# A change to a kernel

A Trainium2 kernel in Tile. Each change is traced through the code before it is run; then its result is given, and at the end why.

## The inputs

From the reference program:

~~~python
D_MODEL = 1024
BATCH = 1
SEQ = 512
DEPTH = 2
CHUNK = 64
Q_BLOCK = 128
EPS = 1e-6
ROPE_THETA = 10000.0
SB_HEAD_DIM = 64
SB_WIDTH = D_MODEL // 2
SB_HEADS = SB_WIDTH // SB_HEAD_DIM
DF_HEAD_DIM = 64
DF_WIDTH = D_MODEL - SB_WIDTH
DF_HEADS = DF_WIDTH // (2 * DF_HEAD_DIM)
MIX_WIDTH = SB_WIDTH + DF_WIDTH
PROJ_WIDTH = 3 * SB_WIDTH + 3 * DF_WIDTH
D_FF = 4 * D_MODEL
kernel_name = "hybrid_stickbreak_diffattn_sqrelu"
_drawn_inputs = setup_inputs
def setup_inputs(seed: int = 0) -> dict:
    key = jax.random.key(seed)
    ks = jax.random.split(key, 14)
    f32 = jnp.float32
    out_scale = (2.0 * DEPTH) ** -0.5
    x = jax.random.normal(ks[0], (BATCH, SEQ, D_MODEL), f32)
    w_in = jax.random.normal(ks[1], (DEPTH, D_MODEL, PROJ_WIDTH), f32) * D_MODEL ** -0.5
    w_o = jax.random.normal(ks[2], (DEPTH, MIX_WIDTH, D_MODEL), f32) * (MIX_WIDTH ** -0.5) * out_scale
    attn_norm = 1.0 + 0.02 * jax.random.normal(ks[3], (DEPTH, D_MODEL), f32)
    subln_norm = 1.0 + 0.02 * jax.random.normal(ks[4], (DEPTH, 2 * DF_HEAD_DIM), f32)
    lam_q1 = 0.1 * jax.random.normal(ks[5], (DEPTH, DF_HEAD_DIM), f32)
    lam_k1 = 0.1 * jax.random.normal(ks[6], (DEPTH, DF_HEAD_DIM), f32)
    lam_q2 = 0.1 * jax.random.normal(ks[7], (DEPTH, DF_HEAD_DIM), f32)
    lam_k2 = 0.1 * jax.random.normal(ks[8], (DEPTH, DF_HEAD_DIM), f32)
    mlp_norm = 1.0 + 0.02 * jax.random.normal(ks[9], (DEPTH, D_MODEL), f32)
    w_ff1 = jax.random.normal(ks[10], (DEPTH, D_MODEL, D_FF), f32) * D_MODEL ** -0.5
    w_ff2 = jax.random.normal(ks[11], (DEPTH, D_FF, D_MODEL), f32) * (D_FF ** -0.5) * out_scale
    final_norm = 1.0 + 0.02 * jax.random.normal(ks[12], (D_MODEL,), f32)
    return {"x": x, "w_in": w_in, "w_o": w_o, "attn_norm": attn_norm,
            "subln_norm": subln_norm, "lam_q1": lam_q1, "lam_k1": lam_k1,
            "lam_q2": lam_q2, "lam_k2": lam_k2, "mlp_norm": mlp_norm,
            "w_ff1": w_ff1, "w_ff2": w_ff2, "final_norm": final_norm}
def setup_inputs(seed=0):
    import zlib
    import numpy as np
    out = dict(_drawn_inputs(seed))
    spreads = {}
    factors = {'attn_norm': 4.3, 'subln_norm': 8.0, 'mlp_norm': 3.566, 'final_norm': 2.888}
    for name, (base, spread) in spreads.items():
        noise = np.random.default_rng([zlib.crc32(name.encode()), seed]).standard_normal(out[name].shape)
        drawn = base * np.exp(spread * noise) if base else spread * noise
        out[name] = __import__('jax').numpy.asarray(drawn.astype(out[name].dtype))
    for name, factor in factors.items():
        out[name] = (out[name] * factor).astype(out[name].dtype)
    return out
~~~

## The kernel

This version passes the check below. Parts that the changes do not touch are left out, as marked.

~~~python
import math
from contextlib import ExitStack
import concourse.bass as bass
import concourse.tile as tile
from concourse import mybir
from concourse.masks import make_identity
from concourse._compat import with_exitstack
F32 = mybir.dt.float32
F32R = mybir.dt.float32r
BF16 = mybir.dt.bfloat16
AF = mybir.ActivationFunctionType
ALU = mybir.AluOpType
AX = mybir.AxisListType
PSUM = bass.MemoryType.PSUM
P = 128
S = 512
D = 1024
L = 2
FF = 4096
KC = D // P
FC = FF // P
GROUPS = 4
GP = FC // GROUPS // 2
EPS = 1e-6
SCALE = 0.125
NEG = -1.0e30
MMC = 0.000422
ORDER = ("d0", "w0", "d1", "d2", "d3", "s0", "u0", "s1", "s2", "s3", "u2")
LAG2, LAG3, KSB = 2, 3, 8
MTB = 1
TB = 6
WARM = 8
RA, RB = (24, 26), (32, 31)
MAN = ()
APART = (("s", 0, 1), ("s", 3, 0), ("s", 3, 1))
_CTX = {}
ASIDE, PAD = 16, 64
BACK, SWAP, HALF, FINE = "back", "swap", "half", "fine"
FIRST_TURNS = [(BACK, a, b) for a in (0, 16, 32, 48) for b in (0, 16, 32, 48)]
FIRST_TURNS += [(BACK, a, b) for a, b in (
    (8, 8), (8, 24), (24, 8), (24, 24), (40, 40), (56, 56), (0, 8), (8, 16), (16, 8), (0, 24), (24, 16))]
FIRST_TURNS += [(w, a, b) for w in (SWAP, HALF, FINE) for a, b in ((0, 0), (0, 16), (16, 16), (16, 32), (16, 0))]
SECOND_TURNS = ((None, 0, 0), (None, 16, 16), (None, 0, 16), (BACK, 0, 0), (BACK, 16, 16), (HALF, 0, 0), (SWAP, 0, 0), (None, 32, 32))
DLY_R, DLY_D, DLY_S, DLY_Q = 3.5, 10.2, 9.0, 6.0
TAIL, ATT, DENSE, CAP = 6.0, 53.0, 145.0, 0.1
FORMS = ("11", "x3", "x2", "21", "x1", "x4", "22")
FORMS2 = ("11", "x3", "21", "x2", "x1", "x4", "22")
SIDE = {"11": 0, "x4": 1, "21": 2, "x1": 3, "x3": 4, "x2": 5, "22": 6}
HOME = {"11": 0, "x1": 0, "x3": 1, "x2": 1, "x4": 1, "22": 2, "21": 2}
CHAIN = {"11": "X", "x2": "X", "x1": "X", "22": "X", "x3": "V", "x4": "V", "21": "Y"}
SUMS = {"11": (1, 0), "x3": (0, 1), "x2": (0, 0), "21": (1, 0), "x1": (0, 1), "x4": (0, 0), "22": (1, 1)}
QUADS = ("11", "12", "22", "21")
SBQ, SBK, SBV, DFQ, DFK, DFV = (i * 512 for i in range(6))
def _unit_list():
    units = []
    def qk(l, cq, ck, b):
        units.append(("p", l, cq + b * P))
        units.append(("p", l, ck + b * P))
    for l in range(L):
        for item in ORDER:
            b = int(item[1])
            if item[0] == "d":
                units.append(("x", l, b, 0))
                units.append(("x", l, b, 1))
            elif item[0] == "s":
                qk(l, SBQ, SBK, b)
            elif item[0] == "w":
                units.extend(("w", l, part) for part in range(4))
            else:
                units.extend(("v", l, SBV + b * P, half) for half in range(2))
        for half in (1, 0):
            for j in range(4):
                units.append(("o", l, half, j))
        for g in range(GROUPS):
            if g == 0:
                units.extend(("1", l, f) for f in range(2 * GP))
            else:
                units.extend(("s", l, g, j, form) for j in range(2) for form in FORMS)
            for form in FORMS2:
                for c in range(GP // 2):
                    units.append(("f", l, g, form, c))
    return units
_UNITS = _unit_list()
def _turn_of(u):
    l, g = u[1], u[2]
    if u[0] == "s":
        n = ((l * 3 + g - 1) * 2 + u[3]) * 7 + FORMS.index(u[4])
        return FIRST_TURNS[n // 2]
    return SECOND_TURNS[l * GROUPS + g]
_INDEX = {u: i for i, u in enumerate(_UNITS)}
_RING = [i for i, u in enumerate(_UNITS) if u[0] not in "fs"]
_SLOT = {u: n for n, u in enumerate(_RING)}
_QUAD = [(l, g, q, c) for l in range(L) for g in range(GROUPS) for c in range(GP // 2) for q in QUADS]
_FIRST = [(l, g, j, q) for l in range(L) for g in range(1, GROUPS) for j in range(2) for q in QUADS]
class _Weights:
    def __init__(self, nc, dram, rawp, splp):
        self.nc, self.dram, self.rawp = nc, dram, rawp
        self.loaded = self.split = self.used = self.turn = 0
        self.raw, self.tiles, self.home, self.then = {}, {}, {}, {}
        self.depth = 3
        self.limit = len(_RING) // L
        self.eager = False
        self.pools = [splp]
        self.owner = {}
        self.rest_of = {}
    def load(self, n):
        while self.loaded < min(n, self.limit):
            i = _RING[self.loaded]
            t = self.rawp.tile([P, 1024], F32, tag="raw", name=f"raw{i}")
            self.nc.sync.dma_start(t, self.dram[self.loaded])
            self.raw[i] = t
            self.loaded += 1
    def round(self, o, src):
        if self.eager:
            return self.nc.vector.tensor_copy(o, src)
        return self.nc.scalar.activation(o, src, AF.Copy)
    def split_part(self, i, a, b):
        nc = self.nc
        if i not in self.tiles and i in self.home:
            self.tiles[i] = self.home[i]
        if i not in self.tiles:
            k = self.spot(i)
            self.owner[k] = i
            self.turn = k + 1
            kind = _UNITS[i][0]
            a, b_ = (0, _turn_of(_UNITS[i])[2]) if kind in "fs" else (0, ASIDE) if kind == "v" else (0, 0)
            hi, lo = (
                self.pools[k // 2].tile([P, 1024 + PAD], F32R, tag=f"w{n}", name=f"w{n}{i}")[:, at : at + 1024]
                for n, at in (("hi", a), ("lo", b_)))
            self.tiles[i] = (hi, lo)
        hi, lo = self.tiles[i]
        raw = self.first if (i, b) == (0, P) else self.raw[i]
        h = self.round(hi[:, a:b], raw[:, a:b])
        self.last = h, nc.vector.tensor_tensor(
            out=lo[:, a:b], in0=raw[:, a:b], in1=hi[:, a:b].bitcast(F32), op=ALU.subtract)
    def spot(self, i):
        n = 2 * len(self.pools) if _UNITS[i][0] in "1fs" else 2
        return self.turn % n if self.turn < n else 0
    def do_split(self, n, ahead=None):
        while self.split < min(n, len(_UNITS)):
            i = self.split
            kind = _UNITS[i][0]
            if ahead is not None and i > ahead and self.owner.get(self.spot(i), -1) >= ahead:
                break
            if kind not in "fs":
                self.load(_SLOT[i] + 1)
            self.split_part(i, 0, 1024)
            self.rest_of[i] = self.last[1]
            self.split += 1
            if kind not in "fs":
                self.load(_SLOT[i] + self.depth)
            for fn in self.then.pop(i, ()):
                fn()
    def next(self, kind, alone=False):
        i = self.used
        assert _UNITS[i][0] in kind
        self.used += 1
        if i > 0 and not alone:
            self.do_split(i + 2 * len(self.pools), i)
        return self.tiles.pop(i)
@with_exitstack
def trunk(ctx, tc, opened, xT, w, w2, w1, gfin, lamv, cos, sin, out):
    nc = tc.nc
    cp = ctx.enter_context(tc.tile_pool(name="cp", bufs=1))
    wraw = ctx.enter_context(tc.tile_pool(name="wraw", bufs=3))
    wspl = ctx.enter_context(tc.tile_pool(name="wspl", bufs=2))
    ps = ctx.enter_context(tc.tile_pool(name="ps", bufs=2, space=PSUM))
    dp = ctx.enter_context(tc.tile_pool(name="dp", bufs=1, space=bass.MemoryType.DRAM))
    banks = {"t": 2, "mm": 2, "s": 3, "o": 1}
    turn = [0]
    ring = [0]
    def bank(tag, name):
        if tag == "any":
            tag = ("mm", "s", "s", "mm", "s")[turn[0] % 5]
            turn[0] += 1
        ring[0] += tag == "s"
        return ps.tile([P, 512], F32, tag=tag, name=name, bufs=banks[tag])
    if MAN:
        ctx.enter_context(tc.manual_schedule(engines={getattr(mybir.EngineType, e) for e in MAN}))
    W = _Weights(nc, w, wraw, wspl)
    cp.tile([P, 32], F32, tag="lead", name="lead")
    begin = cp.tile([P, 192], F32, tag="begin", name="begin")
    g_all, W.first = begin[:, 0:64], begin[:, 64:192]
    x = cp.tile([P, KC, S], F32, tag="x", name="x")
    h_hi = cp.tile([P, KC, S], F32R, tag="h_hi", name="h_hi")
    h_lo = cp.tile([P, KC, S], F32R, tag="h_lo", name="h_lo")
    norms = cp.tile([P, 2, S], F32, tag="norms", name="norms")
    ssq, rbc = norms[:, 0, :], norms[:, 1, :]
    waves = cp.tile([P, 2, S], F32, tag="waves", name="waves")
    cos_t, sin_t = waves[:, 0, :], waves[:, 1, :]
    edge = cp.tile([P, S], F32, tag="edge", name="edge")
    ident = edge[:, 384:512]
    small = cp.tile([P, 64], F32, tag="small", name="small")
    lam_sm = small[:, 0:4].rearrange("p (l m) -> p l m", l=L)
    lam_ex = small[:, 4:8].rearrange("p (l m) -> p l m", l=L)
    raws = [wraw.tile([P, 1024], F32, tag="raw", name=f"raw{i}") for i in range(2)]
    nc.scalar.dma_start(begin, opened)
    nc.scalar.dma_start(raws[0][:, P : 4 * P], w[0][:, P : 4 * P])
    for c in range(KC):
        nc.sync.dma_start(x[:, c, :], xT[c])
        if c % 2 == 0:
            for i in range(c < 4, 2):
                nc.sync.dma_start(raws[i][:, c * P : (c + 2) * P], w[i][:, c * P : (c + 2) * P])
    W.raw = dict(enumerate(raws))
    W.loaded = 2
    W.load(3)
    make_identity(nc, ident)
    mhalf = small[:, 8:12]
    nc.vector.memset(mhalf, -0.5)
    nc.gpsimd.memset(edge[:, 0:384], 0.0)
    prime = small[:, 12:13]
    nc.scalar.activation(prime, mhalf[:, 0:1], AF.Exp)
    zeros = edge.bitcast(BF16)
    pw = bank("t", "warm")
    for _ in range(WARM):
        nc.tensor.matmul(pw, zeros[:, 0:128], zeros[:, 128:640], start=True, stop=True)
    def gcol(which, l, c):
        i = {"attn": l * 8, "mlp": 16 + l * 8, "final": 32, "sub": 40 + l}[which] + c
        return g_all[:, i : i + 1]
    nlam = small[:, 16:18]
    gsub = small[:, 20:22]
    rcol = small[:, 24:28]
    ms = small[:, 28:32]
    mean = small[:, 32:36]
    r2 = small[:, 36:40]
    fin = small[:, 40:64]
    def split(hi, lo, src):
        a = nc.scalar.activation(hi, src, AF.Copy)
        nc.vector.tensor_tensor(out=lo, in0=src, in1=hi.bitcast(F32), op=ALU.subtract)
        return a
    def split_less(hi, lo, src):
        a = nc.scalar.activation(hi, src, AF.Copy, scale=-1.0)
        nc.vector.scalar_tensor_tensor(
            out=lo, in0=src, scalar=-1.0, in1=hi.bitcast(F32), op0=ALU.mult, op1=ALU.subtract)
        return a
    def make_h(c, g):
        a = nc.scalar.activation(h_hi[:, c, :], x[:, c, :], AF.Copy, scale=g)
        return a, nc.vector.scalar_tensor_tensor(
            out=h_lo[:, c, :], in0=x[:, c, :], scalar=g, in1=h_hi[:, c, :].bitcast(F32),
            op0=ALU.mult, op1=ALU.subtract)
    def add_sq(c, first, sqt, eng=nc.gpsimd):
        if first:
            return nc.scalar.activation(ssq, x[:, c, :], AF.Square), None
        sq = sqt("sq")
        s = nc.scalar.activation(sq, x[:, c, :], AF.Square)
        return s, eng.tensor_tensor(out=ssq, in0=ssq, in1=sq, op=ALU.add)
    def behind(a, b):
        tc.add_manual_dep(a.ins, b.ins.name, mybir.DependencyInfo(
            mybir.DependencyClass.NoSync, mybir.DependencyReason.DATA), reason="order")
    W.behind = behind
    def rms_a(src, inv_n, col, name, floor=None, last=None):
        pt = bank("t" if floor is None else "s", "rs_" + name)
        for j in range(4):
            turned = nc.tensor.transpose(pt[:, j * P : (j + 1) * P], src[:, j * P : (j + 1) * P], ident)
            if last is not None:
                behind(turned, last)
        nc.vector.tensor_reduce(out=ms, in_=pt.rearrange("p (j f) -> p j f", j=4), axis=AX.X, op=ALU.add)
        if floor is None:
            nc.vector.tensor_scalar(out=ms, in0=ms, scalar1=inv_n, scalar2=EPS, op0=ALU.mult, op1=ALU.add)
        else:
            nc.vector.scalar_tensor_tensor(
                out=ms, in0=ms, scalar=inv_n, in1=floor, op0=ALU.mult, op1=ALU.add)
        nc.gpsimd.tensor_tensor(out=col, in0=ms, in1=mhalf, op=ALU.pow)
    def rms_square(src, name):
        pt = bank("t", "rs_" + name)
        for j in range(4):
            nc.tensor.transpose(pt[:, j * P : (j + 1) * P], src[:, j * P : (j + 1) * P], ident)
        nc.vector.tensor_reduce(out=mean, in_=pt.rearrange("p (j f) -> p j f", j=4), axis=AX.X, op=ALU.add)
        nc.vector.tensor_scalar(out=mean, in0=mean, scalar1=1.0 / D, scalar2=EPS, op0=ALU.mult, op1=ALU.add)
        nc.vector.reciprocal(r2, mean)
    def rms_b(bc, name, col, tag="t"):
        pt = bank(tag, "rb_" + name)
        for j in range(4):
            nc.tensor.transpose(pt[:, j * P : (j + 1) * P], col[:, j : j + 1].to_broadcast([P, P]), ident)
        nc.scalar.copy(bc, pt)
    def walked(t, way):
        n = t.shape[-1]
        if way == BACK:
            return t.rearrange("p (a b) -> p a b", b=32)[:, ::-1, :]
        if way == SWAP:
            return t.rearrange("p (a b c) -> p a b c", b=2, c=32)[:, :, ::-1, :]
        if way == HALF:
            return t.rearrange("p (a b c) -> p a b c", b=4, c=32)[:, :, ::-1, :]
        return t.rearrange("p (a b c) -> p a b c", b=2, c=16)[:, :, ::-1, :]
    def three(pt, a, b, first, last, goes_on=False, way=None):
        ah, al = a
        bh, bl = b
        if way:
            pt, bh, bl = (walked(e, way) for e in (pt, bh, bl))
        return (
            nc.tensor.matmul(pt, ah, bh, start=first, stop=False, skip_group_check=goes_on),
            nc.tensor.matmul(pt, ah, bl, start=False, stop=False, skip_group_check=goes_on),
            nc.tensor.matmul(pt, al, bh, start=False, stop=last, skip_group_check=goes_on))
    def hpair(c):
        return h_hi[:, c, :], h_lo[:, c, :]
    def wpair(u, c, n=P):
        return u[0][:, c * n : (c + 1) * n], u[1][:, c * n : (c + 1) * n]
    def block(name, tag="mm"):
        pt = bank(tag, name)
        u = W.next("px" if name[0] == "p" else "1")
        for c in range(KC):
            three(pt, wpair(u, c), hpair(c), c == 0, c == KC - 1)
            yield pt if c == KC - 1 else None
    def constants(a2):
        nc.sync.dma_start(cos_t, cos)
        nc.sync.dma_start(sin_t, sin)
        lam_in = a2.tile([P, L * 4 * 64], F32, tag="t", name="lam_in", bufs=TB)
        nc.sync.dma_start(lam_in, lamv.partition_broadcast(P))
        lam4 = lam_in.rearrange("p (l j d) -> p l j d", l=L, j=4)
        lam_pr = a2.tile([P, L, 2, 128], F32, tag="t", name="lam_pr", bufs=TB)[:, :, :, 0:64]
        for l in range(L):
            for m in range(2):
                nc.vector.tensor_mul(lam_pr[:, l, m, :], lam4[:, l, 2 * m, :], lam4[:, l, 2 * m + 1, :])
                nc.vector.tensor_reduce(out=lam_sm[:, l, m : m + 1], in_=lam_pr[:, l, m, :], axis=AX.X, op=ALU.add)
        nc.scalar.activation(lam_ex.rearrange("p l m -> p (l m)"), lam_sm.rearrange("p l m -> p (l m)"), AF.Exp)
        for l in range(L):
            li = 0.8 - 0.6 * math.exp(-0.3 * l)
            nc.vector.tensor_sub(nlam[:, l : l + 1], lam_ex[:, l, 1:2], lam_ex[:, l, 0:1])
            nc.vector.tensor_scalar_add(nlam[:, l : l + 1], nlam[:, l : l + 1], -li)
            nc.vector.tensor_scalar_mul(gsub[:, l : l + 1], gcol("sub", l, 0), 1.0 - li)
    opened_by = []
    for l in range(L):
        with ExitStack() as actx:
            am = actx.enter_context(tc.tile_pool(name=f"am{l}", bufs=1))
            ap_ = actx.enter_context(tc.tile_pool(name=f"at{l}", bufs=1))
            a2 = actx.enter_context(tc.tile_pool(name=f"a2{l}", bufs=2))
            a3 = actx.enter_context(tc.tile_pool(name=f"a3{l}", bufs=2))
            md_hi = am.tile([P, 4, S], F32R, tag="mdh", name=f"mdh{l}")
            md_lo = ap_.tile([P, 4, S], F32R, tag="mdl", name=f"mdl{l}")
            vs = ap_.tile([P, 4, 8, P], F32R, tag="vs", name=f"vs{l}")
            vd_hi = ap_.tile([P, 4, 512], F32R, tag="vdh", name=f"vdh{l}")
            vd_lo = ap_.tile([P, 4, 512], F32R, tag="vdl", name=f"vdl{l}")
            ms_hi, ms_lo = vd_hi, vd_lo
            turned_ = ap_.tile([P, 2816], F32R, tag="turned", name=f"turned{l}")
            xh, xl, zh, zl = (turned_[:, a:b] for a, b in ((0, 896), (896, 1792), (1792, 2304), (2304, 2816)))
            firsts = [turned_[:, a : a + 1280].rearrange("p (a t) -> p a t", a=2)[:, :, 0:256] for a in (0, 896)]
            nc.gpsimd.memset(zh[:, 0:128].bitcast(F32), 0.0)
            nc.gpsimd.memset(zl[:, 0:128].bitcast(F32), 0.0)
            def tt(name):
                return a2.tile([P, S], F32, tag="t", name=name, bufs=TB)
            def parts(name):
                return a2.tile([P, 2, 2, S], F32R, tag="hl", name=name)
            if l == 0:
                W.eager = True
                W.split_part(0, 0, P)
                W.eager = False
                opened = make_h(0, gcol("attn", 0, 0))
                behind(opened[1], W.last[1])
                W.split_part(1, 0, 2 * P)
                for a, b in zip(W.last, opened):
                    behind(a, b)
                ahead = W.last
                W.split_part(0, P, 2 * P)
                for a, b in zip(W.last, ahead):
                    behind(a, b)
                for c in range(1, KC):
                    if c % 2 == 0:
                        for i in range(2):
                            W.split_part(i, c * P, (c + 2) * P)
                            if (c, i) == (2, 0):
                                for a, b in zip(W.last, opened):
                                    behind(a, b)
                    opened = make_h(c, gcol("attn", 0, c))
                    if c == 1:
                        for a, b in zip(opened, W.last):
                            behind(a, b)
                W.split = 2
            else:
                pts, halfway, opened = opened_by.pop()
            first = W.split
            for i in range(2):
                W.home[first + i] = tuple(
                    m[:, 2 * i : 2 * i + 2, :].rearrange("p e t -> p (e t)") for m in (md_hi, md_lo))
            if l:
                W.do_split(first + 1)
                behind(W.last[0], halfway[0])
                ahead = W.last[0]
                W.do_split(first + 2)
                behind(W.last[0], ahead)
                behind(W.last[1], opened[1])
            squares = [add_sq(c, c == 0, tt, nc.vector) for c in range(KC)]
            behind(squares[0][0], opened[0])
            behind(squares[1][1], opened[1])
            for a, b in zip(squares[1:], squares):
                behind(a[0], b[0])
            W.do_split(first + 1)
            if l == 0:
                behind(squares[2][0], W.last[0])
                behind(squares[2][1], W.last[1])
            W.do_split(first + 2)
            if l:
                behind(squares[4][0], W.last[0])
                behind(squares[4][1], W.last[1])
            else:
                constants(a2)
            def evict_v(pt, b, half):
                for n in range(2):
                    tb = 2 * half + n
                    src, r = pt[:, 256 * n : 256 * n + 256], rcol[:, tb : tb + 1]
                    hi, lo = (vs[:, tb, 2 * b : 2 * b + 4, a : a + 64] for a in (0, 64))
                    src = src.rearrange("p (h e) -> p h e", h=4)
                    nc.scalar.activation(hi, src, AF.Copy, scale=r)
                    nc.vector.scalar_tensor_tensor(
                        out=lo, in0=src, scalar=r, in1=hi.bitcast(F32), op0=ALU.mult, op1=ALU.subtract)
                if half == 1:
                    for i in (b, b + 1):
                        ready[("vs", i)] = clock[0] + 2.5
            def values_of(b):
                pts = [bank("mm", f"p{l}u{b}{half}") for half in range(2)]
                for part in range(2):
                    u = W.next("v")
                    for half, pt in enumerate(pts):
                        for n in range(4):
                            c = 4 * part + n
                            wh, wl = wpair(u, n, 256)
                            for q in range(2):
                                o = pt[:, 256 * q : 256 * q + 256]
                                t = slice((2 * half + q) * P, (2 * half + q + 1) * P)
                                nc.tensor.matmul(o, h_hi[:, c, t], wh, start=c == q == 0, stop=False)
                                nc.tensor.matmul(o, h_hi[:, c, t], wl, start=False, stop=False)
                                nc.tensor.matmul(o, h_lo[:, c, t], wh, start=False, stop=c == KC - 1 and q == 1)
                            if c == KC - 1:
                                evict_v(pt, b, half)
                            yield
            def all_values():
                pts = [bank(tag, f"p{l}w{tb}") for tb, tag in enumerate(("s", "s", "s", "o"))]
                for part in range(4):
                    u = W.next("w")
                    for n in range(2):
                        c = 2 * part + n
                        wide = wpair(u, n, 512)
                        for tb, pt in enumerate(pts):
                            h = [e[:, c, tb * P : (tb + 1) * P] for e in (h_hi, h_lo)]
                            W.product = three(pt, h, wide, c == 0, c == KC - 1)[2]
                            if c == KC - 1:
                                hi, lo, r = vd_hi[:, tb, :], vd_lo[:, tb, :], rcol[:, tb : tb + 1]
                                nc.scalar.activation(hi, pt, AF.Copy, scale=r)
                                nc.vector.scalar_tensor_tensor(
                                    out=lo, in0=pt, scalar=r, in1=hi.bitcast(F32), op0=ALU.mult, op1=ALU.subtract)
                            yield
                for i in range(4):
                    ready[("vd", i)] = clock[0] + 2.5
            stacks = {}
            heads = {}
            tops = {}
            ends = {}
            later = []
            def defer(delay, fn):
                later.append((clock[0] + delay, fn))
                later.sort(key=lambda e: e[0])
            def stack_tiles(kind, b, which):
                nm = f"{l}{kind}{b}{which}"
                if which == "k":
                    pair = a2.tile([P, 2, 2, S], F32R, tag="stk", name="st" + nm)
                    out = [pair[:, 0], pair[:, 1], pair]
                else:
                    out = [a2.tile([P, 2, S], F32R, tag="stq", name="st" + nm)]
                stacks[(kind, b, which)] = out
                return out
            def move(dst, src):
                nc.sync.dma_start(dst.bitcast(F32), src.bitcast(F32))
            def evict_s(pt, kind, b, which):
                nm = f"{l}{kind}{b}{which}"
                t = tt("t" + nm)
                nc.vector.scalar_tensor_tensor(
                    out=t, in0=pt, scalar=SCALE if which == "q" else 1.0, in1=rbc, op0=ALU.mult, op1=ALU.mult)
                if which == "q":
                    heads[("hl", b)] = parts("hl" + nm)
                hl = heads[("hl", b)][:, :, "qk".index(which), :]
                split(hl[:, 0, :], hl[:, 1, :], t)
                def stack():
                    st = stack_tiles(kind, b, which)
                    for m in range(2):
                        r = slice(64 * m, 64 * m + 64)
                        if which == "q":
                            move(st[0][:, m, :], hl[r, :, :])
                        else:
                            for half in range(2):
                                move(st[half][:, m, :], hl[r, half, :].unsqueeze(1).to_broadcast([64, 2, S]))
                if which == "q":
                    defer(DLY_Q, stack)
                else:
                    stack()
                    ready[(kind, b)] = clock[0] + DLY_S
            def evict_d(pt, kind, b, which):
                nm = f"{l}{kind}{b}{which}"
                u, v = tt("u" + nm), tt("v" + nm)
                nc.vector.tensor_mul(u, pt, cos_t)
# ... lines 489 to 510 left out
            def scores(pt, st, m, i):
                wp = P * (i + 1)
                q = st["q"][0]
                k, kl, pair = st["k"]
                qs = slice(i * P, (i + 1) * P)
                if i == 0:
                    both = pt[:, 0:256].rearrange("p (a k) -> p a k", a=2)
                    nc.tensor.matmul(both, q[:, m, qs], pair[:, :, m, 0:P], start=True, stop=True)
                    return
                nc.tensor.matmul(pt[:, 0:wp], q[:, m, qs], k[:, m, 0:wp], start=True, stop=False)
                nc.tensor.matmul(pt[:, 0:wp], q[:, m, qs], kl[:, m, 0:wp], start=False, stop=True)
            def s1_sb(u):
# ... lines 523 to 525 left out
                for i in (2 * half, 2 * half + 1):
# ... lines 527 to 530 left out
                    keep = a2.tile([P, S], F32, tag="ks", name="keep" + nm, bufs=KSB)
                    sig = a2.tile([P, S], F32, tag="ks", name="sig" + nm, bufs=KSB)
                    C = a3.tile([P, S + 1], F32, tag="C", name="C" + nm)
# ... lines 534 to 547 left out
            def s1_df(u):
# ... lines 549 to 551 left out
                if half == 0:
                    tops[b] = a3.tile([P, 4], F32, tag="top", name=f"top{l}{b}", bufs=3)
                top = tops[b]
                for i in (2 * half, 2 * half + 1):
                    wd = P * (i + 1)
                    nm = f"{l}d{b}{i}"
                    sm = a3.tile([P, 5], F32, tag="sm", name="sm" + nm, bufs=4)
# ... lines 559 to 561 left out
                    for m in range(2):
                        pt = bank("s", f"S{nm}{m}") if both is None else both[:, 256 * m : 256 * m + 256]
                        scores(pt, st, m, i)
                        p = a2.tile([P, S], F32, tag="ks", name=f"p{nm}{m}", bufs=KSB)
# ... lines 566 to 600 left out
            def table(fn, last):
                a = nc.scalar.activation(prime, mhalf[:, 0:1], fn)
                behind(a, last)
# ... lines 604 to 621 left out
            def s3(u, parts_):
# ... lines 623 to 653 left out
                if kind == "s":
                    if m == 0:
                        heads[("mt", b)] = a2.tile([P, S], F32, tag="mt", name=f"mt{l}{b}", bufs=MTB)
# ... lines 657 to 662 left out
                else:
                    os_ = a2.tile([P, S], F32, tag="mt", name=f"os{l}{b}", bufs=MTB)
# ... lines 665 to 667 left out
                    rc = a3.tile([P, 4], F32, tag="rc", name=f"rc{l}{b}")
# ... lines 669 to 680 left out
            def ok(key):
                return ready.get(key, 1e9) <= clock[0]
            late = []
            def start_norm():
                b, os_, sqo, rc = late[0]
                floor = a3.tile([P, 4], F32, tag="floor", name=f"floor{l}{b}")
                nc.vector.scalar_tensor_tensor(
                    out=floor, in0=tops[b], scalar=EPS, in1=tops[b], op0=ALU.mult, op1=ALU.mult)
                rms_a(sqo, 1.0 / P, rc, f"d{l}{b}", floor)
                return 0.43
            def finish():
                b, os_, _, rc = late.pop(0)
                rb = tt(f"rb{l}{b}")
                rms_b(rb, f"d{l}{b}", rc, "s")
                nc.gpsimd.tensor_mul(os_, os_, rb)
                split(md_hi[:, b, :], md_lo[:, b, :], os_)
                return 0.43
# ... lines 698 to 710 left out
            def values(u, parts_):
                while not ok(("v" + u["kind"], u["b"])):
                    yield 0
                yield from s3(u, parts_)
# ... lines 715 to 737 left out
            def wo(half):
                for j in range(4):
                    u = W.next("o")
                    for dd in range(2):
                        db = 2 * j + dd
                        pt = bank("mm" if half else "any", f"wo{l}{half}{db}")
                        for e in range(4):
                            a = u[0][:, e * 256 + dd * P : e * 256 + dd * P + P]
                            b_ = u[1][:, e * 256 + dd * P : e * 256 + dd * P + P]
                            mh, ml = (md_hi, md_lo) if half else (ms_hi, ms_lo)
                            three(pt, (a, b_), (mh[:, e, :], ml[:, e, :]), e == 0, e == 3)
                            if e < 3:
                                yield 3 * 0.216
# ... lines 751 to 755 left out
            def dense(pts):
# ... lines 757 to 773 left out
                def walk(name, kind, b, which):
                    if kind in "wu":
                        for _ in all_values() if kind == "w" else values_of(b):
                            yield None
                    else:
                        yield from block(name, "mm")
# ... lines 780 to 796 left out
                yield from wo(1)
            at = attn()
            done = 2 * KC * 3 * 0.216 if l else 0.0
            spent = credit = 0.0
            live = True
            for cost in dense(pts if l else None):
# ... lines 803 to 807 left out
                while live and credit > 0:
                    c = next(at, None)
                    if c is None:
                        live = False
# ... lines 812 to 817 left out
            clock[0] = 1e8
            for c in at:
                left += c
            print("attn", l, "dense", done, "spent", spent, "left", left)
# ... lines 822 to 825 left out
        with ExitStack() as fctx:
            fe = fctx.enter_context(tc.tile_pool(name=f"fe{l}", bufs=1))
            fp = fctx.enter_context(tc.tile_pool(name=f"ff{l}", bufs=1))
            f2 = fctx.enter_context(tc.tile_pool(name=f"f2{l}", bufs=2))
            last = l == L - 1
            y = {q: (fe if q == (0, 0) else fp).tile([P, 2, 512], F32, tag=f"y{q[0]}{q[1]}", name=f"y{q[0]}{q[1]}_{l}")
                 for q in ((0, 0), (1, 0), (0, 1), (1, 1))}
            def quad(g, q, c):
                return w2[((l * GROUPS + g) * GP // 2 + c) * len(QUADS) + QUADS.index(q)]
            kept = {(k, c): fp.tile([P, 1024], F32, tag=f"q{k}{c}", name=f"q{k}{c}_{l}")
# ... lines 836 to 838 left out
            for j in range(2):
                hi = fp.tile([P, 7, 2, 256], F32R, tag=f"Ah{j}", name=f"Ah{j}_{l}")
                lo = fp.tile([P, 3648], F32R, tag=f"Al{j}", name=f"Al{j}_{l}")[:, 0 : 7 * 520]
                lo = lo.rearrange("p (k b) -> p k b", k=7)[:, :, 0:512].rearrange("p k (a t) -> p k a t", a=2)
                sides.append([hi, lo])
            hx = [fp.tile([P, 3, 4, 256], F32R, tag=f"hx{n}", name=f"hx{n}_{l}") for n in "hl"]
            def fetch(g, form, c):
                t = W.raw[_INDEX[("f", l, g, form, c)]] = kept[(HOME[form], c)]
                nc.sync.dma_start(t, quad(g, "12" if form == "x3" else form, c))
                if form == "x3":
                    nc.gpsimd.dma_start(t, quad(g, "22", c), accum_op=ALU.add)
            def grow(g, form, q, c):
                t = W.raw[_INDEX[("f", l, g, form, c)]] = kept[(HOME[form], c)]
                if q == form:
                    nc.sync.dma_start(t, quad(g, q, c))
                else:
                    nc.gpsimd.dma_start(t, quad(g, q, c), accum_op=ALU.add)
            def on_chip(g, c):
                t = W.raw[_INDEX[("f", l, g, "x4", c)]] = kept[(1, c)]
                nc.vector.tensor_tensor(out=t, in0=t, in1=kept[(2, c)], op=ALU.add)
            def then(unit, fn, *args):
                W.then.setdefault(_INDEX[unit], []).append(lambda: fn(*args))
# ... lines 861 to 863 left out
            def bring(n, role):
                if n == len(groups):
                    return
                if role not in spots:
                    spots[role] = wraw.tile([P, 1024], F32, tag="raw", name=f"first_{role}{l}")
                g, j = groups[n]
                quads = {"a": ("11",), "b": ("12", "11"), "c": ("22",), "d": ("21",), "e": ("12", "22")}[role]
                for q in quads:
                    at = w1[_FIRST.index((l, g, j, q))]
                    if q == quads[0]:
                        nc.sync.dma_start(spots[role], at)
                    else:
                        nc.gpsimd.dma_start(spots[role], at, accum_op=ALU.add)
                for form in serves[role]:
                    W.raw[_INDEX[("s", l, g, j, form)]] = spots[role]
            def add(to, by):
                nc.vector.tensor_tensor(out=spots[to], in0=spots[to], in1=spots[by], op=ALU.add)
            def skip():
                W.turn = (W.turn + 1) % 4
            def let_load():
                W.limit += len(_RING) // L if not last else 0
                W.load(W.loaded + W.depth)
# ... lines 886 to 920 left out
            if not last:
                park = dp.tile([KC, P, S], F32, tag="park", name="park")
                for c in range(KC):
                    nc.sync.dma_start(park[c], x[:, c, :])
            def tt2(out, a, b, op):
                return nc.vector.tensor_tensor(out=out, in0=a, in1=b, op=op)
            def evict_whole(pt, k):
                pair, which = k // 2, k % 2
                F = spots["de"[pair % 2]].rearrange("p (a t) -> p a t", a=4)
# ... lines 930 to 950 left out
            def scaled(out, c0, half, other, op):
                for c in range(4):
                    a = nc.vector.scalar_tensor_tensor(
                        out=out[:, c, :], in0=x[:, c0 + c, half], scalar=gcol("mlp", l, c0 + c), in1=other[:, c, :],
                        op0=ALU.mult, op1=op)
                    behind(a, ends["h"][1])
# ... lines 957 to 974 left out
            def temp(k, name):
                if k == 3:
                    return bank("o", name)
                while ring[0] % 3 != k:
                    bank("s", "skip")
                return bank("s", name)
            def chunk(j, k):
                return x[:, ((4, 5, 6, 7), (4, 5, 0, 1))[j][k], :]
            def quad_group(g, j, banks_):
                nm = f"{l}{g}{j}"
                X, V, Y = (temp(k, f"{n}{nm}") for k, n in zip(banks_, "XVY"))
                sx, v3 = x[:, 2, :], x[:, 3, :]
                F = [chunk(j, k) for k in range(4)]
# ... lines 988 to 991 left out
                for form in FORMS:
# ... lines 993 to 995 left out
                    for pr in range(2):
                        for c in range(4):
                            at = 512 * pr + P * c
                            three(to[:, 256 * pr : 256 * pr + 256], (u[0][:, at : at + P], u[1][:, at : at + P]),
                                  (h[0][:, c, :], h[1][:, c, :]),
                                  form in ("11", "x3") and pr == c == 0, pr == 1 and c == 3, True,
                                  _turn_of(("s", l, g, j, form))[0])
                    if form == "11":
                        nc.scalar.copy(Y, X)
# ... lines 1005 to 1031 left out
            def rest_of_forms(j, form):
                F = [chunk(j, k) for k in range(4)]
                hi, lo = ([e[:, k, :, :].rearrange("p a t -> p (a t)") for k in range(7)] for e in sides[j])
                if form == "21":
                    split(hi[2], lo[2], F[3])
                elif form == "x2":
                    split_less(hi[5], lo[5], F[2])
                elif form == "22":
                    tt2(F[3], F[2], F[3], ALU.subtract)
                    split(hi[6], lo[6], F[3])
            fresh = set() if last else set(y)
            def place(tb, j):
                return y[(tb // 2, j)][:, tb % 2, :]
# ... lines 1045 to 1057 left out
            def forth(tb, j):
                pt = bank("t", f"xT{tb}{j}")
                for k in range(4):
                    nc.tensor.transpose(pt[:, k * P : (k + 1) * P], x[:, 4 * j + k, tb * P : (tb + 1) * P], ident)
                nc.scalar.activation(place(tb, j), pt, AF.Copy, scale=-1.0 if j else 1.0)
            columns, rests = {}, []
            def back(c):
                pt = bank("t", f"yT{l}{c}")
                for tb in range(4):
                    nc.tensor.transpose(pt[:, tb * P : (tb + 1) * P], place(tb, c // 4)[:, c % 4 * P : (c % 4 + 1) * P], ident)
                columns[c] = nc.vector.tensor_tensor(
                    out=x[:, c, :], in0=x[:, c, :], in1=pt, op=ALU.add if c < 4 else ALU.subtract)
                return make_h(c, gcol("attn", l + 1, c))
            def square(tb, j):
                return nc.scalar.activation(
                    ft(f"junk{tb}{j}"), place(tb, j), AF.Square, accum_out=fin[:, 4 * tb + 4 + j : 4 * tb + 5 + j])
            def add_half(bank_):
                o = place(3, 1)[:, 0:256]
                return nc.vector.scalar_tensor_tensor(
                    out=o, in0=bank_[:, 0:256], scalar=r2[:, 3:4], in1=o, op0=ALU.mult, op1=ALU.add)
            def last_row(bank_):
                half = [place(3, 1)[:, 0:256], bank_[:, 0:256]]
                m = [fin[:, n : n + 1] for n in (16, 17, 18, 19, 0)]
                by = r2[:, 3:4]
                ends = [nc.scalar.activation(
                    ft(f"junk3{n}")[:, 0:256], half[n], AF.Square, scale=by if n else 1.0,
                    accum_out=m[4] if n else m[1]) for n in range(2)]
                part = nc.vector.tensor_scalar(
                    out=m[2], in0=m[0], scalar1=m[1], scalar2=D * EPS, op0=ALU.add, op1=ALU.add)
                whole = nc.vector.tensor_tensor(out=m[4], in0=m[4], in1=m[2], op=ALU.add)
                nc.gpsimd.tensor_tensor(out=m[3], in0=m[4], in1=mhalf[:, 0:1], op=ALU.pow)
                return ends, part, whole
            def store_last(bank_):
                o = place(3, 1)
                done = store(3, 0, True)
                for n in range(2):
                    cols = slice(256 * n, 256 * n + 256)
                    nc.vector.scalar_tensor_tensor(
                        out=o[:, cols], in0=bank_[:, 0:256] if n else o[:, cols],
                        scalar=fin[:, 19:20], in1=x[:, 0, 0:256] if n else gf[1][:, cols], op0=ALU.mult, op1=ALU.mult)
                    nc.sync.dma_start(out[3, :, 512 + 256 * n : 768 + 256 * n], o[:, cols])
                return done
            def root(tb):
                m = [fin[:, 4 * tb + 4 + n : 4 * tb + 5 + n] for n in range(4)]
                s = nc.vector.tensor_scalar(
                    out=m[2], in0=m[0], scalar1=m[1], scalar2=D * EPS, op0=ALU.add, op1=ALU.add)
                nc.gpsimd.tensor_tensor(out=m[3], in0=m[2], in1=mhalf[:, 0:1], op=ALU.pow)
                return s
            def weigh(tb, j):
                o = place(tb, j)
                return nc.vector.tensor_mul(o, o, gf[j])
            def store(tb, j, weighed):
                o = place(tb, j)
                r = fin[:, 4 * tb + 7 : 4 * tb + 8]
                if weighed:
                    done = nc.scalar.activation(o, o, AF.Copy, scale=r)
                else:
                    done = nc.vector.scalar_tensor_tensor(
                        out=o, in0=o, scalar=r, in1=gf[j], op0=ALU.mult, op1=ALU.mult)
                (nc.scalar if (tb, j) == (3, 0) else nc.sync).dma_start(out[tb, :, 512 * j : 512 * j + 512], o)
                return done
            def in_order(*steps):
                for p, q in zip(steps[1:], steps):
                    behind(p, q)
            gf = [x[:, 2, :], x[:, 3, :]]
            def ft(name):
                n = turn[0] = turn[0] + 1
                return x[:, 4 + n % 4, :]
            for g in range(GROUPS):
# ... lines 1127 to 1133 left out
                else:
                    for k in range(2 * GP):
# ... lines 1136 to 1142 left out
                        h_form(min(k - 1, 5) if last and k < 7 else k)
                        for form, at in (("x3", 3), ("21", 5)):
                            if k == at:
                                for c in range(GP // 2):
                                    fetch(0, form, c)
# ... lines 1148 to 1150 left out
                for form in FORMS2:
# ... lines 1152 to 1171 left out
                    for n, (c, i, r, part) in enumerate(work):
# ... lines 1173 to 1177 left out
                        mine = [m for m, e in enumerate(work) if e[2:] == (r, part)]
                        pt, b_ = to[r], wpair(u, i, 512)
                        if part:
                            pt = halves[part - 1][:, 0:256]
                            b_ = [e[:, 256 * part - 256 : 256 * part] for e in b_]
                        three(pt, (hi[:, SIDE[form], rs], lo[:, SIDE[form], rs]), b_,
                              opens and n == mine[0] and part < 2, n == mine[-1], not opens,
                              None if part else _turn_of(("f", l, g, form, c))[0])
                        if tail and last and n == 3:
                            squares += [square(0, 0), seed, square(1, 0)]
# ... lines 1188 to 1237 left out
def _layout(inputs):
# ... lines 1239 to 1241 left out
    for i, n in enumerate(_RING):
        u = _UNITS[n]
        kind, l = u[0], u[1]
        if kind == "p":
# ... lines 1246 to 1292 left out
def kernel(**inputs):
# ... lines 1294 to 1301 left out
    for name, a in laid.items():
        arrays[f"in_{name}"] = a
        args.append(nc.dram_tensor(f"in_{name}", a.shape, _mybir.dt.from_np(a.dtype), kind="ExternalInput").ap())
    args.append(nc.dram_tensor("out_xT", (4, P, D), F32, kind="ExternalOutput").ap())
# ... lines 1306 to 1310 left out
~~~

## The check

Each version is built for the chip and then run in the instruction-level simulator with its race detector on. The run must end, and the outputs must be finite and agree with the reference within bounds. A version can fail by a data race, a semaphore race, a deadlock, NaN or inf, wrong values, a read of memory that it has not written, or a refusal by the build. The simulator fills memory that was never written with NaN and refuses most reads of bytes that still belong to an earlier tile. Tile gives a tile its slot at its first write; tiles of one tag take their slots in the order in which the code first writes them, while other ready work may be reordered; a deadlock over slots is found when the kernel is built.

## Change 1, to the kernel above

~~~diff
--- before.py
+++ after.py
@@ -123,10 +123,10 @@
             self.owner[k] = i
             self.turn = k + 1
             kind = _UNITS[i][0]
-            a, b_ = (0, _turn_of(_UNITS[i])[2]) if kind in "fs" else (0, ASIDE) if kind == "v" else (0, 0)
+            at_hi, at_lo = _turn_of(_UNITS[i])[1:] if kind in "fs" else (0, ASIDE) if kind == "v" else (0, 0)
             hi, lo = (
                 self.pools[k // 2].tile([P, 1024 + PAD], F32R, tag=f"w{n}", name=f"w{n}{i}")[:, at : at + 1024]
-                for n, at in (("hi", a), ("lo", b_)))
+                for n, at in (("hi", at_hi), ("lo", at_lo)))
             self.tiles[i] = (hi, lo)
         hi, lo = self.tiles[i]
         raw = self.first if (i, b) == (0, P) else self.raw[i]
~~~

### Trace

1. There is one hunk, in `_Weights.split_part`. The pair `a, b_` is renamed `at_hi, at_lo`. For kinds "f" and "s" the pair becomes `_turn_of(_UNITS[i])[1:]` instead of `(0, _turn_of(_UNITS[i])[2])`. The tuple that feeds `[:, at : at + 1024]` takes the new names. The buffers touched are tags `whi` and `wlo`, each `[P, 1024 + PAD]` F32R. No semaphore, bank, pool or tile shape is touched.

2. Does the conditional expression still unpack into two values? A turn is a triple `(way, a, b)`, so `[1:]` is a pair. Slicing binds before `if`, and the other branches are `(0, ASIDE)` and `(0, 0)`. `at_hi` and `at_lo` are assigned before the generator's outer tuple is evaluated.

3. Is `_turn_of` in range? For "s" the largest n is ((1*3+3-1)*2+1)*7+6 = 83, giving index 41. `FIRST_TURNS` holds 16+11+15 = 42 entries. For "f" the index `l * GROUPS + g` ends at 7 of 8 entries. The indexing therefore ends on the last entry of each list.

4. The old line overwrote the parameter `a`, which is later used in `hi[:, a:b]`, `raw[:, a:b]` and `lo[:, a:b]`. The new line leaves it alone. Does any call that creates a tile have nonzero `a`? The first calls are `W.split_part(0, 0, P)` and `W.split_part(1, 0, 2 * P)`, both with 0. The following `W.split_part(0, P, 2 * P)` finds the tile present, as do the loop calls with `c * P`. `do_split` passes `0, 1024`. So `a` was 0 at each creation before the change and is 0 after it, and the written columns stay 0 to 1023 of each view.

5. Does the shifted hi view leave its tile? The largest first offset is 56 in `(56, 56)`, so columns 56 to 1079 of 1088 are used. The first four-by-four set ends at 48+1024 = 1072, and the second turns at 32+1024 = 1056. A middle trip, `(24, 8)`, puts hi at 24 to 1047 and lo at 8 to 1031. Allocation is unchanged at 1088*4 = 4352 bytes per tile per partition, so there is no growth.

6. Could a consumer read from the unshifted base, where columns 0 to at-1 are now unwritten? `self.tiles[i] = (hi, lo)` stores the sliced views, and `next` returns `self.tiles.pop(i)`. The printed consumers of these kinds index relative to that view: `u[0][:, at : at + P]` with `at` at most 512+384 for "s", and `wpair(u, i, 512)` for "f". Both reach column 1023 at most, which the split writes. The bare tile has no name kept outside the generator, so the pad has no printed reader.

7. Does `walked` survive an offset on bh? For "f" it views a 512-column slice as (a b) with b=32, or with 64- or 128-column groups; 512 divides by each. For the "half" slices the way is `None`. For "s" the walked operands are `h[0]` and `h[1]`, not the weights, whose `P`-wide slices only move. The walk permutes pt, bh and bl alike, so the offset alters no pairing of columns.

8. Are the operands legal at the new addresses? Offsets of 8, 16, 24, 32, 40, 48 and 56 elements are 32 to 224 bytes, multiples of the 4-byte element. The Trainium skill's SBUF page requires a start at a multiple of the element size. The writers are a ScalarE or VectorE rounding copy and a VectorE subtract; both now write or read hi at such an address, with partitions unchanged from 0.

9. Can a shifted hi write race with the earlier tenant of the slot? A write to columns 56 to 1079 could meet old reads of columns 0 to 1023. Slot reuse goes by tile: the new tile is taken from tag `whi` in the same creation order, and its first write waits on the release of the earlier tile, which depends on all of that tile's accessors. Within a tile, the subtract's `in1=hi[:, a:b].bitcast(F32)` and the matmuls read the very range the copy wrote, so the tracked dependency covers them. `spot`, `owner` and `turn` are untouched, so no new slot cycle appears.

10. Could the values differ? The raw bytes, rounding, residual and product order are the same; only the SBUF columns that hold hi differ. `_layout` and `quad_group` are partly left out, but they supply raws or take the views, and no printed line of theirs takes an absolute hi column.

11. Forecast: the version should run and give the same numbers. The riskiest new access is the hi view at offset 56, closed by `[P, 1024 + PAD]` with PAD = 64 and by writer and readers sharing one view.

Verdict before the run: it passes the check (chance of passing: 96 in 100).

### Result

The version passed the check. It also gave the right result on a Trainium2 chip.

## Why change 1 passed

A near version read memory that it had not written, or went out of bounds:

~~~text
RuntimeError: Attempt to read data for sbuf tensor whi62_3535 (id: 442) accessed memory that's potentially conflicting with
  - whi58_3412 (line 128, id: 434)
~~~

From that version to this one:

~~~diff
--- before.py
+++ after.py
@@ -124,8 +124,8 @@
             self.turn = k + 1
             kind = _UNITS[i][0]
-            a, b_ = _turn_of(_UNITS[i])[1:] if kind in "fs" else (0, ASIDE) if kind == "v" else (0, 0)
+            at_hi, at_lo = _turn_of(_UNITS[i])[1:] if kind in "fs" else (0, ASIDE) if kind == "v" else (0, 0)
             hi, lo = (
                 self.pools[k // 2].tile([P, 1024 + PAD], F32R, tag=f"w{n}", name=f"w{n}{i}")[:, at : at + 1024]
-                for n, at in (("hi", a), ("lo", b_)))
+                for n, at in (("hi", at_hi), ("lo", at_lo)))
             self.tiles[i] = (hi, lo)
         hi, lo = self.tiles[i]
@@ -286,5 +286,5 @@
         ah, al = a
         bh, bl = b
-        if 0:
+        if way:
             pt, bh, bl = (walked(e, way) for e in (pt, bh, bl))
         return (
~~~

The easiest place to break is the name that holds the new hi offset. `split_part(self, i, a, b)` also uses its parameter in `hi[:, a:b]`, `raw[:, a:b]` and `lo[:, a:b]`. The change unpacks the offsets into `at_hi, at_lo`, so `do_split`'s `0, 1024` still fills the whole 1024-column view.

The near version unpacked into `a, b_`. By `_unit_list`, unit 62 is `("s", 0, 1, 1, "x3")`; `_turn_of` gives n = 8, entry 4, `(BACK, 16, 0)`. The units of kinds "f" and "s" before it all have a hi offset of 0, so 62 is the first at risk. With `a` = 16 the writes cover `hi[:, 16:1024]`, and columns 0 to 15 of the view (16 to 31 of the tile) are left unwritten. The slot's earlier tenant, unit 58, had offset 0 and had filled those bytes. The message names exactly that pair: a read of `whi62_3535` conflicting with `whi58_3412`.

The rule that most reads may not touch an earlier tile's bytes comes from the checker and its message; the clobbered parameter comes from the code. The old line also overwrote `a`, but with 0, which equals the parameter at every call that creates a tile. The shifted view itself fits: 56 + 1024 = 1080, within 1088. The other differing line, `if 0:` against `if way:`, only reorders columns within the same slices, so it neither makes nor removes this fault.

The trace in hindsight. The forecast was right. Step 4 decided it: it saw that the old line overwrote the parameter and that the new names leave `hi[:, a:b]` starting at 0 when a tile is created. Steps 3 and 5 bound the rest: 42 first turns with last index 41, and the widest hi view ending at column 1079 of 1088. Step 10 leaned on the partly left-out `_layout` and `quad_group`; the result settles that no hidden line depends on the old hi columns, and the chip run gave the right values as well.

To carry over. When an edit makes a temporary carry a value that used to be constant, check whether its name is also a parameter used later in the function, and take the first call where the new value differs from that constant.
